# A change to a kernel

A Trainium2 kernel in raw Bass. Each change is traced through the code before it is run; then its result is given, and at the end why.

## The inputs

From the reference program:

~~~python
D_MODEL = 1024
BATCH = 1
SEQ = 512
DEPTH = 2
DEC_BATCH = 1
DEC_SEQ = 64
PAST_LEN = 1024
CHUNK = 64
N_A = DEPTH // 2
N_B = DEPTH - N_A
GROUP = 16
N_GROUPS = D_MODEL // GROUP
P_STATE = 64
HEAD_DIM = 64
V_DIM = 2 * HEAD_DIM
N_HEADS = D_MODEL // V_DIM
D_FF = ((8 * D_MODEL // 3 + 127) // 128) * 128
ROPE_THETA = 10000.0
Q_BLOCK = 128
ALPHA = (2 * DEPTH) ** 0.25
BETA = (8 * DEPTH) ** -0.25
LN_EPS = 1e-5
RMS_EPS = 1e-5
kernel_name = 'yoco_s5_diffattn_streaming_step'
~~~

The reference program's inputs, by name, type and shape:

~~~text
x_prompt: float32 [1, 512, 1024]
x_sample: float32 [1, 64, 1024]
cache_k: float32 [1, 1024, 8, 2, 64]
cache_v: float32 [1, 1024, 8, 128]
state_ssm_re: float32 [1, 1, 64, 64]
state_ssm_im: float32 [1, 1, 64, 64]
ln_g: float32 [2, 3, 1024]
ln_b: float32 [2, 3, 1024]
ffn_w_in: float32 [2, 2, 1024, 5632]
ffn_w_out: float32 [2, 2, 2816, 1024]
ssm_a_re: float32 [1, 64, 64]
ssm_a_im: float32 [1, 64, 64]
ssm_log_dt: float32 [1, 64]
ssm_b_re: float32 [1, 64, 64, 16]
ssm_b_im: float32 [1, 64, 64, 16]
ssm_c_re: float32 [1, 64, 16, 64]
ssm_c_im: float32 [1, 64, 16, 64]
ssm_d: float32 [1, 1024]
ssm_w_glu: float32 [1, 1024, 2048]
attn_w_q: float32 [1, 1024, 1024]
attn_w_kv: float32 [1024, 2048]
attn_lam: float32 [1, 4, 64]
attn_subln_g: float32 [1, 128]
attn_w_o: float32 [1, 1024, 1024]
~~~

## The kernel

This version passes the check below. Parts that the changes do not touch are left out, as marked.

~~~python
import math
from contextlib import ExitStack
import numpy as np
import concourse.bass as bass
from concourse import mybir
F32 = mybir.dt.float32
F32R = mybir.dt.float32r
I32 = mybir.dt.int32
ALU = mybir.AluOpType
ACT = mybir.ActivationFunctionType
AX = mybir.AxisListType
P = 128
# ... lines 13 to 20 left out
HD, NH = 64, 8
# ... lines 22 to 28 left out
NT = (2 * P, T - 2 * P)
# ... lines 30 to 87 left out
LN_TURN = {(0, 0): 0, (1, 0): 1, (0, 1): 2, (2, 0): 3, (1, 1): 4, (2, 1): 5}
# ... lines 89 to 139 left out
def build(nc, x_prompt, x_sample, cache_k, cache_v, state_re, state_im, ln_g, ln_b, w_in, w_out,
# ... lines 141 to 144 left out
    with ctx:
# ... lines 146 to 173 left out
        small = keep("small", [P, 16])
# ... lines 175 to 246 left out
        stz = km("stz", [P, 2, 8])
# ... lines 248 to 407 left out
        def act_in(act, f, h, p, beside=None):
            N = NT[h]
# ... lines 410 to 429 left out
        def dve_in(dve, f, h, p, beside=None):
            N = NT[h]
# ... lines 432 to 474 left out
        def pool_in(pool, f, h, p, beside=None):
            N = NT[h]
# ... lines 477 to 517 left out
        def act_ln(act, ln, h, split=None):
# ... lines 519 to 538 left out
            nc.scalar.activation(rstd[:, 0:N], misc[:, 3, 0:N], ACT.Sqrt, scale=1.0 / D,
                                 bias=small[:, 0:1]).then_inc(ln_sd, 1)
# ... lines 541 to 627 left out
        def act_ln_quick(act, ln, h):
            e, N, A = LN_TURN[ln, h], NT[h], nc.scalar
            q = QUICK.index((ln, h))
            act.wait_ge(ln_mm1, e + 1)
            A.activation(cb[:, 0:N], misc[:, 3, 0:N], ACT.Copy, scale=1.0 / D).then_inc(ln_mean, 1)
            yield
            for d in range(DT):
# ... lines 635 to 637 left out
                A.activation(sqq[d % 4][:, 0:N], r[:, d, CS[h]], ACT.Square).then_inc(ln_sq, 1)
                if d == 3:
                    yield
            A.activation(small[:, 8:9], small[:, 0:1], ACT.Sqrt)
            yield
            act.wait_ge(ln_mm2, e + 1)
            A.activation(rstd[:, 0:N], misc[:, 3, 0:N], ACT.Sqrt, scale=1.0 / D, bias=small[:, 0:1]).then_inc(ln_sd, 1)
            yield from idle(2)
            for d in range(DT):
                col = ln * DT + d
                act.wait_ge(ln_mul, 8 * e + d + 1)
                A.activation(xh[h][:, d, :], r[:, d, CS[h]], ACT.Identity, scale=vec[:, col:col + 1],
                             bias=vec[:, 48 + col:49 + col]).then_inc(xh_ready[h], 1)
                A.activation(r[:, d, CS[h]], r[:, d, CS[h]], ACT.Identity, scale=vec[:, col:col + 1],
# ... lines 652 to 749 left out
        def dve_setup(dve):
            V = nc.vector
            V.memset(ones[:, :], 1.0)
            V.memset(small[:, :], LN_EPS)
# ... lines 754 to 823 left out
        def dve_rest(dve):
# ... lines 825 to 833 left out
            link(dve, V.tensor_scalar(small[:, 3:4], vec[:, 104:105], 1.0 - LAM_INIT, None, ALU.mult))
# ... lines 835 to 885 left out
        def dve_lam(dve):
# ... lines 887 to 893 left out
            link(dve, V.tensor_tensor(small[:, 1:2], X[16][:, 1:2], X[16][:, 0:1], ALU.subtract))
            link(dve, V.tensor_scalar(small[:, 1:2], small[:, 1:2], -LAM_INIT, None, ALU.add))
            link(dve, V.memset(small[0:DEC, 4:5], 1.0))
            link(dve, V.tensor_copy(small[DEC:P, 4:5], small[DEC:P, 1:2]))
# ... lines 898 to 1372 left out
        def dve_glu(dve, h, beside=None):
            N = NT[h]
# ... lines 1375 to 1414 left out
        def dve_rope(dve, key, h, done, dst, beside=None):
            N = NT[h]
# ... lines 1417 to 1556 left out
        ITEMS = 2 * NH
# ... lines 1558 to 1565 left out
        s_sq = sem("o_squares_summed")
# ... lines 1567 to 1573 left out
        z_max = sem("sample_maxima")
        z_exp = sem("sample_exponentials")
# ... lines 1576 to 1593 left out
        def out_bank(it):
            return misc[:, 3 if it + 1 < 2 * ITEMS else 2, 0:P]
# ... lines 1596 to 1612 left out
        def pe_items(pe, part):
            def scores(it):
# ... lines 1615 to 1619 left out
                elif it == ITEMS:
# ... lines 1621 to 1643 left out
            def output(it):
                i, h = ITEM[it]
                pe.wait_ge(s_ptc, it + 1)
                if it % ITEMS == 0:
# ... lines 1648 to 1653 left out
            first = part * ITEMS
            for k in range(ITEMS + 2):
                if k >= 2:
                    transposes(first + k - 2)
                if k < ITEMS:
# ... lines 1659 to 1663 left out
        def dve_items(dve, part):
            V = nc.vector
            def maxima(it):
                i, _ = ITEM[it]
                st = sts[:, it % 4]
                dve.wait_ge(s_sc, it + 1)
                V.reduce_max(st[:, 0:2], misc[:, 0:2, 0:(i + 1) * P], axis=AX.X).then_inc(v_mx, 1)
                dve.wait_ge(v_mx, it + 1)
                V.tensor_scalar(st[:, 2:4], st[:, 0:2], -SCALE, None, ALU.mult).then_inc(s_max, 1)
            def combine(it):
                i, _ = ITEM[it]
                st, e, kn = sts[:, it % 4], ex[part][it % 2], (i + 1) * P
                dve.wait_ge(s_exp, 2 * it + 2)
                V.reciprocal(st[:, 6:8], st[:, 4:6]).then_inc(v_rc, 1)
                dve.wait_ge(v_rc, 2 * it + 1)
                V.scalar_tensor_tensor(out=st[:, 8:9], in0=st[:, 4:5], scalar=small[:, 1:2], in1=st[:, 7:8],
                                       op0=ALU.mult, op1=ALU.mult).then_inc(v_rc, 1)
                dve.wait_ge(v_rc, 2 * it + 2)
                V.scalar_tensor_tensor(out=e[:, 0, 0:kn], in0=e[:, 1, 0:kn], scalar=st[:, 8:9], in1=e[:, 0, 0:kn],
                                       op0=ALU.mult, op1=ALU.add).then_inc(s_pr, 1)
            first = part * ITEMS
            for k in range(ITEMS + 1):
                if k:
                    combine(first + k - 1)
                if k < ITEMS:
                    maxima(first + k)
                yield from idle(2)
        def act_items(act, part):
            A = nc.scalar
            def exps(it):
                i, _ = ITEM[it]
                kn = (i + 1) * P
                act.wait_ge(s_max, it + 1)
                wait(act, s_pt, it - 1)
                for m in range(2):
                    A.activation(ex[part][it % 2][:, m, 0:kn], misc[:, m, 0:kn], ACT.Exp, scale=SCALE,
                                 bias=sts[:, it % 4, 2 + m:3 + m], accum_out=sts[:, it % 4, 4 + m:5 + m]
                                 ).then_inc(s_exp, 1)
            def copied(it):
                i, _ = ITEM[it]
                act.wait_ge(s_pt, it + 1)
                wait(act, s_o, it - 1)
                A.copy(pT[part][it % 2][:, 0:(i + 1) * P], misc[:, 2, 0:(i + 1) * P]).then_inc(s_ptc, 1)
            def evict(it):
                i, h = ITEM[it]
                act.wait_ge(s_o, it + 1)
                A.activation(otok[:, i % 2, h * P:(h + 1) * P], out_bank(it), ACT.Copy,
                             scale=sts[:, it % 4, 6:7]).then_inc(s_oe, 1)
                A.activation(junk[part][:, :], out_bank(it), ACT.Square, scale=sts[:, it % 4, 6:7],
                             accum_out=ssq[:, i * NH + h:i * NH + h + 1]).then_inc(s_sq, 1)
            first = part * ITEMS
            for k in range(ITEMS + 2):
                if k >= 2:
                    copied(first + k - 2)
                yield
                if k < ITEMS:
                    exps(first + k)
                if k >= 2:
                    evict(first + k - 2)
                yield
        def act_roots(act, part):
            act.wait_ge(s_sq, (part + 1) * ITEMS)
            nc.scalar.activation(nrm[:, 0, part * ITEMS:(part + 1) * ITEMS], ssq[:, part * ITEMS:(part + 1) * ITEMS],
                                 ACT.Sqrt, scale=1.0 / P, bias=small[:, 0:1]).then_inc(s_ns, 1)
            yield
        def dve_norms(dve, part):
            dve.wait_ge(s_ns, part + 1)
            dve.wait_ge(s_oe, (part + 1) * ITEMS)
            nc.vector.reciprocal(nrm[:, 1, part * ITEMS:(part + 1) * ITEMS], nrm[:, 0, part * ITEMS:(part + 1) * ITEMS]
                                 ).then_inc(s_nr, 1)
            dve.wait_ge(s_nr, part + 1)
            for i in range(2):
                o3 = otok[:, i].rearrange("p (h e) -> p h e", h=NH)
                col = part * ITEMS + i * NH
                nc.vector.tensor_tensor(o3, o3, nrm[:, 1, col:col + NH].unsqueeze(2).broadcast_to([P, NH, P]),
                                        ALU.mult).then_inc(s_on, 1)
            yield
        def pair_bank(part, pair):
            return 2 if part else pair % 2
        def pe_pair(pe, part, pair):
            pe.wait_ge(s_on, 2 * part + 2)
            if part:
                wait(pe, s_ol, pair)
            elif pair > 1:
                pe.wait_ge(x_ready[0], X_ATT + 2 * (pair - 1))
            for q in range(2):
                for i in range(2):
                    c = (2 * pair + q) * P
                    mm = nc.tensor.transpose(misc[:, pair_bank(part, pair), (2 * q + i) * P:(2 * q + i + 1) * P],
                                             otok[:, i, c:c + P], ident[:])
            mm.then_inc(s_ot, 1)
        def pair_out(part, pair):
            return misc[:, pair_bank(part, pair)].rearrange("p (q n) -> p q n", q=2)
        def act_pair(act, part, pair):
            act.wait_ge(s_ot, 4 * part + pair + 1)
            nc.scalar.activation(xh[part][:, 2 * pair:2 * pair + 2, 0:2 * P], pair_out(part, pair), ACT.Copy,
                                 scale=small[:, 3:4]).then_inc(s_oh if part else xh_ready[0], 1 if part else 2)
        def dve_pair(dve, part, pair):
            if part:
                dve.wait_ge(s_oh, pair + 1)
            else:
                dve.wait_ge(xh_ready[0], X_ATT + 2 * pair + 2)
            nc.vector.scalar_tensor_tensor(out=xl[part][:, 2 * pair:2 * pair + 2, 0:2 * P], in0=pair_out(part, pair),
                                           scalar=small[:, 3:4],
                                           in1=xh[part][:, 2 * pair:2 * pair + 2, 0:2 * P].bitcast(F32),
                                           op0=ALU.mult, op1=ALU.subtract).then_inc(s_ol if part else x_ready[0], 1 if part else 2)
        def pe_sample(pe):
            def scores(h):
                b = h % 2
                pe.wait_ge(z_qs, 2 * h + 2)
                pe.wait_ge(s_kl[b], 16 * (h // 2 + 1))
                if h:
                    pe.wait_ge(z_exp, 2 * h)
                else:
                    pe.wait_ge(s_exp, 4 * ITEMS)
                for c in range(2):
# ... lines 1780 to 1785 stand in the diff
                nc.tensor.matmul(misc[:, 3, 0:DEC], qd[b][:, :], kT[:, h, SEQ:T], start=True, stop=True,
                                 skip_group_check=True).then_inc(z_own, 1)
            def folds(h):
                b = h % 2
                pe.wait_ge(z_w, h + 1)
                if h:
                    pe.wait_ge(z_ptc, 2 * h)
                else:
                    pe.wait_ge(s_sq, 2 * ITEMS)
                wait(pe, s_ol, min(max(h - 1, 0), 4))
                if h + 1 < NH:
                    pe.wait_ge(z_max, h + 2)
                wait(pe, z_fin, h)
                for kt in range(PAST // P):
                    nc.tensor.matmul(misc[:, 2, kt * DEC:(kt + 1) * DEC], exS[b][:, kt * P:(kt + 1) * P], dw[b][:, :],
                                     start=True, stop=True, skip_group_check=True)
                nc.tensor.matmul(misc[:, 3, DEC:2 * DEC], exS[b][:, PAST:PAST + P], dw[b][:, :],
                                 start=True, stop=True, skip_group_check=True).then_inc(z_pt, 1)
            def output(h):
                b = h % 2
                pe.wait_ge(z_ptc, 2 * h + 2)
                pe.wait_ge(s_cv[b], 16 * (h // 2 + 1))
                wait(pe, z_exp, min(2 * h + 4, 2 * NH))
                for kt in range(PAST // P):
                    half = slice(kt % 2 * DEC, kt % 2 * DEC + DEC)
                    nc.tensor.matmul(misc[half, 3, P:2 * P], pTS[b][:, kt * DEC:(kt + 1) * DEC], cv[b][:, kt, :],
                                     start=kt < 2, stop=kt == PAST // P - 1, skip_group_check=True)
                nc.tensor.matmul(misc[0:DEC, 3, P:2 * P], pTS[b][:, PAST // P * DEC:], vtok[:, 4, h * P:(h + 1) * P],
                                 start=False, stop=True, skip_group_check=True).then_inc(z_o, 1)
# ... lines 1815 to 1821 stand in the diff
                if k:
                    output(k - 1)
                if 2 <= k < 6:
                    pe_pair(pe, 1, k - 2)
                yield
            pe.wait_ge(z_fold, 2)
            pe.wait_ge(s_ol, 4)
            for h in range(NH):
                mm = nc.tensor.transpose(misc[:, 0, h * DEC:(h + 1) * DEC], otok_s[:, h * P:(h + 1) * P],
                                         ident[0:DEC, 0:DEC])
            mm.then_inc(s_ot, 1)
            yield
        def dve_sample(dve):
            V = nc.vector
            V.tensor_tensor(fold[:, :], ident[:, 0:DEC], ident[:, DEC:P], ALU.add).then_inc(z_fold, 1)
            V.memset(vtok[DEC:P, 4, :], 0.0)
            def maxima(h):
# ... lines 1839 to 1844 stand in the diff
                dve.wait_ge(z_st, 2 * h + 1)
                V.tensor_tensor(st[:, 2:3], st[:, 0:1], st[:, 1:2], ALU.max).then_inc(z_st, 1)
                dve.wait_ge(z_st, 2 * h + 2)
                V.tensor_scalar(st[:, 3:4], st[:, 2:3], -SCALE, None, ALU.mult).then_inc(z_max, 1)
            def weights(h):
                st = stz[:, h % 2]
                dve.wait_ge(z_exp, 2 * h + 2)
                V.tensor_tensor(st[:, 4:5], st[:, 4:5], st[:, 5:6], ALU.add).then_inc(z_sum, 1)
                dve.wait_ge(z_sum, 3 * h + 1)
                V.reciprocal(st[:, 7:8], st[:, 4:5]).then_inc(z_sum, 1)
                dve.wait_ge(z_sum, 3 * h + 2)
                V.tensor_tensor(st[:, 6:7], st[:, 7:8], small[:, 4:5], ALU.mult).then_inc(z_sum, 1)
                dve.wait_ge(z_sum, 3 * h + 3)
                dve.wait_ge(z_fold, 1)
                wait(dve, z_pt, h - 1)
                V.tensor_scalar(dw[h % 2][:, :], fold[:, :], st[:, 6:7], None, ALU.mult).then_inc(z_w, 1)
            def evict(h):
                dve.wait_ge(z_o, h + 1)
                V.tensor_copy(otok_s[:, h * P:(h + 1) * P], misc[0:DEC, 3, P:2 * P]).then_inc(z_part, 1)
                dve.wait_ge(z_part, h + 1)
                V.tensor_tensor(otok_s[:, h * P:(h + 1) * P], otok_s[:, h * P:(h + 1) * P], misc[DEC:P, 3, P:2 * P],
                                ALU.add).then_inc(z_fin, 1)
# ... lines 1867 to 1874 stand in the diff
                if k == 1:
                    yield from dve_norms(dve, 1)
                else:
                    yield
                if k < NH:
                    weights(k)
                if k:
                    evict(k - 1)
                if 2 <= k < 6:
                    dve_pair(dve, 1, k - 2)
                yield
            dve.wait_ge(s_ns, 3)
            V.reciprocal(nrm[0:DEC, 1, 32:40], nrm[0:DEC, 0, 32:40]).then_inc(s_nr, 1)
            dve.wait_ge(s_nr, 3)
            o3 = otok_s[:, :].rearrange("p (h e) -> p h e", h=NH)
            dve.wait_ge(z_fin, NH)
            V.tensor_tensor(o3, o3, nrm[0:DEC, 1, 32:40].unsqueeze(2).broadcast_to([DEC, NH, P]), ALU.mult
                            ).then_inc(z_fold, 1)
            dve.wait_ge(xh_ready[1], X_ATT + 8)
            V.scalar_tensor_tensor(out=xl[1][:, :, 2 * P:NT[1]], in0=misc[:, 0, :].rearrange("p (h n) -> p h n", h=NH),
                                   scalar=small[:, 3:4], in1=xh[1][:, :, 2 * P:NT[1]].bitcast(F32), op0=ALU.mult,
                                   op1=ALU.subtract).then_inc(x_ready[1], 8)
            yield
        def act_load_k(act, h):
            act.dma_start(kTc[h % 2][:, :], scr_k[h]).then_inc(s_kl[h % 2], 16)
        def act_load_v(act, h):
            act.dma_start(cv[h % 2][:], cache_v[0].rearrange("(a p) h e -> p a h e", p=P)[:, :, h]
                          ).then_inc(s_cv[h % 2], 16)
        def act_sample(act):
            A = nc.scalar
            def exps(h):
                st, b = stz[:, h % 2], h % 2
                act.wait_ge(z_max, h + 1)
                wait(act, z_pt, h - 1)
                A.activation(exS[b][:, 0:PAST], misc[:, 0:2, :].rearrange("p c n -> p (c n)"), ACT.Exp, scale=SCALE,
                             bias=st[:, 3:4], accum_out=st[:, 4:5]).then_inc(z_exp, 1)
                A.activation(exS[b][:, PAST:PAST + DEC], misc[:, 3, 0:DEC], ACT.Exp, scale=SCALE,
                             bias=st[:, 3:4], accum_out=st[:, 5:6]).then_inc(z_exp, 1)
            def copied(h):
                b = h % 2
                act.wait_ge(z_pt, h + 1)
                wait(act, z_o, h - 1)
                A.copy(pTS[b][:, 0:PAST // P * DEC], misc[:, 2, :]).then_inc(z_ptc, 1)
                A.copy(pTS[b][:, PAST // P * DEC:], misc[:, 3, DEC:2 * DEC]).then_inc(z_ptc, 1)
            def evict(h):
                act.wait_ge(z_fin, h + 1)
                A.activation(junk[1][0:DEC, :], otok_s[:, h * P:(h + 1) * P], ACT.Square,
                             accum_out=ssq[0:DEC, 32 + h:33 + h]).then_inc(z_sq, 1)
            for k in range(NH + 1):
                if k == 1:
                    yield from act_roots(act, 1)
                else:
                    yield
                if k:
                    copied(k - 1)
                if k < NH:
                    exps(k)
                if k + 2 < NH:
                    act.wait_ge(z_sc, k + 1)
                    act_load_k(act, k + 2)
                yield
                if k:
                    evict(k - 1)
                    if k + 1 < NH:
                        act_load_v(act, k + 1)
# ... lines 1940 to 1945 stand in the diff
            act.wait_ge(s_ot, 9)
# ... lines 1947 to 1953 stand in the diff
                    pe_pair(pe, 0, pair)
                    yield
            if part:
                return together(pe_items(pe, 1), chained(idle(SAMPLE), pe_sample(pe)))
            return chained(pe_items(pe, 0), idle(4), ends())
        def dve_attn(dve, part):
            def ends():
                for pair in range(4):
                    dve_pair(dve, 0, pair)
                    yield
            if part:
                return together(dve_items(dve, 1), chained(idle(SAMPLE), dve_sample(dve)))
            return chained(dve_items(dve, 0), idle(3), dve_norms(dve, 0), idle(2), ends())
        def act_attn(act, part):
            def ends():
                for pair in range(4):
                    act_pair(act, 0, pair)
                    yield
            def loads():
                act.wait_ge(s_vc, 5)
                for b in range(2):
                    act.wait_ge(s_kst[b], 64)
                    act_load_k(act, b)
                    act_load_v(act, b)
                yield
            if part:
                return together(loads(), act_items(act, 1), chained(idle(SAMPLE), act_sample(act)))
            return chained(act_items(act, 0), act_roots(act, 0), idle(3), ends())
        def pool_attn(pool, part):
            return chained(idle(SAMPLE - 4), pool_stage_s(pool)) if part else idle(0)
        s_yt = sem("y_transposed")
        s_yca = sem("y_rows_copied_act")
        s_yo = sem("y_stored")
        def y_psum():
            return misc[:, 2:4].rearrange("p c n -> p (c n)")
        def pe_y_a(pe):
            for i in TILES_OF[0]:
                wait(pe, s_yca, i)
                for d in range(DT):
                    pe.wait_ge(ln_out, 8 * 10 + d + 1)
                    mm = nc.tensor.transpose(y_psum()[:, d * P:(d + 1) * P], r[:, d, i * P:(i + 1) * P], ident[:])
                mm.then_inc(s_yt, 1)
                yield from idle(4)
        def act_y_a(act):
            for i in TILES_OF[0]:
                yield
                act.wait_ge(s_yt, i + 1)
                nc.scalar.copy(ytok[i][:, :], y_psum()).then_inc(s_yca, 1)
                yield
                act.wait_ge(s_yca, i + 1)
                act.dma_start(y_prompt[0, TT[i][0]:TT[i][0] + P], ytok[i][:, :]).then_inc(s_yo, 16)
                yield from idle(2)
        s_yg = sem("last_norm_loaded")
        s_yb = sem("second_rows_transposed")
        s_yk = sem("second_rows_copied")
        s_ybn = sem("second_rows_stats")
        s_yag = sem("second_rows_moments")
        s_ysd = sem("second_rows_deviation")
        s_yrs = sem("second_rows_scale")
        s_yce = sem("second_rows_centred")
        s_yn = sem("second_rows_normed")
        Y_LAST = 2 * FT + (len(PARTS) - 1) * DT
        def y_rows(i):
            return TT[TILES_OF[1][i]][1]
        def pe_y_b(pe):
            for d in range(DT):
                n = FIRST["out", 3, 1, 2] + d
                pe.wait_ge(drained[n % PSS], n // PSS + 1)
                if d == 0:
                    pe.wait_ge(s_yca, 2)
                    pe.wait_ge(ln_sd, LN_TURN[5, 0] + 1)
                wait(pe, s_yk, 2 * (d - 3))
                for i, tile in enumerate(TILES_OF[1]):
                    t0, rows_ = TT[tile]
                    mm = nc.tensor.transpose(misc[0:rows_, d % 4, i * P:(i + 1) * P], r[:, d, t0:t0 + rows_], ident[:])
                mm.then_inc(s_yb, 1)
                yield
        def act_y_b(act):
            for d in range(DT):
                act.wait_ge(s_yb, d + 1)
# ... lines 2034 to 2039 left out
            nc.scalar.activation(ysd[:, 0, :], yagg[:, :, 1], ACT.Sqrt, bias=small[:, 0:1]).then_inc(s_ysd, 1)
# ... lines 2041 to 2412 left out
~~~

## The check

Each version is built for the chip and then run in the instruction-level simulator with its race detector on. The run must end, and the outputs must be finite and agree with the reference within bounds. A version can fail by a data race, a semaphore race, a deadlock, NaN or inf, wrong values, a read of memory that it has not written, or a refusal by the build. The simulator fills memory that was never written with NaN and refuses most reads of bytes that still belong to an earlier tile. The race detector takes semaphore waits and drains, with what follows from them, as order. Queue order serves between TensorE's matmuls and transposes, except in the row-tile case below; on another engine it does not order a compute instruction's write after an earlier compute instruction's read, whatever the distance. It also counts as data races, when nothing orders them, two engines on one PSUM bank and 32-partition quadrant, reads included; two matmuls from different row tiles of one tiling mode into one bank and quadrant; and two Pool instructions in which different Q7 cores both read or both write the same 16 partitions, the cores being counted from each operand's start partition. A wait on an engine's compute instruction covers its earlier compute instructions. Most reads of SBUF or PSUM bytes last written under another tensor's name are refused, padding included.

## Change 1, to the kernel above

~~~diff
--- before.py
+++ after.py
@@ -1780,6 +1780,8 @@
                     mm = nc.tensor.matmul(misc[:, c, :], qd[b][:, :], kTc[b][:, c * 512:(c + 1) * 512],
                                           start=True, stop=True)
                 mm.then_inc(z_sc, 1)
+            def own_scores(h):
+                b = h % 2
                 if h == 0:
                     pe.wait_ge(s_sq, 2 * ITEMS - 1)
                 wait(pe, z_fin, h - 1)
@@ -1815,7 +1817,11 @@
             for k in range(NH + 1):
                 if k < NH:
                     scores(k)
-                yield
+                if 0 < k < NH:
+                    own_scores(k)
+                yield
+                if k == 0:
+                    own_scores(k)
                 if k:
                     folds(k - 1)
                 yield
@@ -1839,6 +1845,8 @@
                 st = stz[:, h % 2]
                 dve.wait_ge(z_sc, h + 1)
                 V.reduce_max(st[:, 0:1], misc[:, 0:2, :].rearrange("p c n -> p (c n)"), axis=AX.X).then_inc(z_big, 1)
+            def own_maxima(h):
+                st = stz[:, h % 2]
                 dve.wait_ge(z_own, h + 1)
                 V.reduce_max(st[:, 1:2], misc[:, 3, 0:DEC], axis=AX.X).then_inc(z_st, 1)
                 dve.wait_ge(z_big, h + 1)
@@ -1867,8 +1875,11 @@
             for k in range(NH + 1):
                 if k < NH:
                     maxima(k)
+                if 0 < k < NH:
+                    own_maxima(k)
                 yield
                 if k == 0:
+                    own_maxima(k)
                     dve.wait_ge(s_o, 2 * ITEMS)
                     for b in range(2):
                         V.memset(exS[b][:, PAST + DEC:], 0.0)
@@ -1940,6 +1951,7 @@
                 if 2 <= k < 6:
                     act_pair(act, 1, k - 2)
                 yield
+            A.activation(small[:, 9:10], small[:, 0:1], ACT.Sqrt)
             act.wait_ge(z_sq, NH)
             A.activation(nrm[0:DEC, 0, 32:40], ssq[0:DEC, 32:40], ACT.Sqrt, scale=1.0 / P,
                          bias=small[0:DEC, 0:1]).then_inc(s_ns, 1)
@@ -1947,7 +1959,7 @@
             A.activation(xh[1][:, :, 2 * P:NT[1]], misc[:, 0, :].rearrange("p (h n) -> p h n", h=NH), ACT.Copy,
                          scale=small[:, 3:4]).then_inc(xh_ready[1], 8)
             yield
-        SAMPLE = 2 * ITEMS + 2
+        SAMPLE = 2 * ITEMS + 1
         def pe_attn(pe, part):
             def ends():
                 for pair in range(4):
~~~

### Trace

1. The diff, in order.
 - Hunk 1 moves the own-token matmul of PE `scores(h)` into `own_scores(h)`: bank 3, columns 0:64, `z_own`, with the waits on `s_sq` and `z_fin`.
 - Hunk 2 issues `own_scores(k)` beside `scores(k)` for k from 1 to 7, and one segment later for k = 0.
 - Hunks 3 and 4 split DVE `maxima(h)` in the same way: `z_big` stays, while `z_own`, `z_st` and `z_max` move to `own_maxima`.
 - Hunk 5 adds an ACT Sqrt from `small[:, 0:1]` to `small[:, 9:10]`.
 - Hunk 6 lowers `SAMPLE` from 34 to 33 (`ITEMS` = 16).

2. Rounds. The body of `together` is left out; one segment of each child per round, items first, is assumed. ACT items do `copied(k-2)` in round 2k, then `exps(k)` and `evict(k-2)` in round 2k+1. DVE combines in round 2k. The PE yields are partly left out; two per trip fit the rest. The final rounds:
 - Round 32: DVE `combine(31)`, ACT `copied(30)`, PE `transposes(30)`.
 - Round 33: PE `output(30)`, ACT `evict(30)`.
 - Round 34: PE `transposes(31)`, ACT `copied(31)`.
 - Round 35: PE `output(31)`, ACT `evict(31)`.

 The sample stream now starts in round 33 and used to start in 34.

3. Can PE `scores(0)` in round 33 overwrite banks 0 and 1 too early? It waits `s_exp >= 64`. Each item gives 2, so all 32 items have been exponentiated, and `exps(31)` waited `s_max >= 32`, which follows the DVE maximum through `v_mx`. The item readers of both banks are finished. `transposes(31)` goes to bank 2. Closed by `pe.wait_ge(s_exp, 4 * ITEMS)`.

4. Can `own_scores(0)` hit bank 3 while item 30 is still there? `out_bank(30)` is bank 3, since 31 < 32; `out_bank(31)` is bank 2. `pe.wait_ge(s_sq, 31)` needs the square of `evict(30)`, the last reader of bank 3. The later `output(31)` writes bank 2, so it neither collides with the DVE and ACT reads of bank 3 nor clears its bits. Closed.

5. Is there a cycle at the start?
 - PE round 33: `scores(0)` needs `s_exp` 64 (ACT round 31), `s_kl[0]` 16 (loads issued at the start) and `z_qs` 2 from Pool. The body of `pool_stage_s` is left out, so its own waits cannot be tested.
 - DVE round 33: `maxima(0)` needs `z_sc` 1, from that PE step.
 - PE round 34: `transposes(31)` needs the combine of DVE round 32. Then `own_scores(0)` needs `s_sq` 31, from ACT round 33, itself fed by PE `output(30)` in round 33.
 - ACT round 34: `copied(31)`, then `exps(0)` on `z_max` 1.
 - DVE round 34: `own_maxima(0)` gives `z_max` before `dve.wait_ge(s_o, 32)`. That wait needs `output(31)` in PE round 35, which needs `s_ptc` 32, given by `copied(31)` ahead of `exps(0)` in ACT's queue.

 No printed edge closes a loop.

6. Middle trip, h = 3. `scores(3)` waits `z_exp >= 6`, so both exponentials of head 2 have read banks 0, 1 and 3. `own_scores(3)` follows in the same segment and waits `z_fin >= 2`, so the eviction of head 1 is over. Output 1 already waited for `z_ptc` 4, so ACT has copied that head's folds out of bank 3. For h = 1, `z_exp >= 2` protects bank 3, columns 0:64. Last trip, h = 7: `z_exp >= 14` and `z_fin >= 6`; k = 8 calls neither function. The order for k from 1 up is the old one.

7. DVE counts. `own_maxima(h)` raises `z_st` to 2h+1, waits it, raises it to 2h+2, waits it, then gives `z_max` h+1. `z_big` is waited at h+1 inside the same function, so `st[:, 0:1]` has landed. `st` and its slot `h % 2` are defined again, as is `b` on PE. Reuse of slot 0 by head 2 follows DVE's own wait on `z_st` 2, and `z_max` of head 0 is awaited by ACT before its exponentials. Each semaphore keeps one incrementing engine and the same totals: 8, 8, 16 and 8.

8. What passed between ACT instructions has changed. Formerly `exps(0)` came in round 35, after `evict(31)` had waited `s_o >= 32`. Now it comes in round 34, ahead of `evict(31)`. Does its write to `exS[0]` need `output(31)` finished? The only printed hint is the DVE line `dve.wait_ge(s_o, 2 * ITEMS)` before `V.memset(exS[b][:, PAST + DEC:], 0.0)`, which suggests reused storage. If that storage held `ex[1]`, the write is still ordered: `copied(31)` waited `s_pt >= 32`, after PE's last read of `ex[1]`. If it held `pT[1]` or another operand of `output(31)`, nothing printed would order the write. The allocation of `exS` is left out, so the question stays open as a risk and not a demonstrated overlap.

9. Bank 2 after the shift. `evict(31)` reads it in ACT round 35, now behind `exps(0)`, and `folds(0)` waits `s_sq >= 32` before writing it. `act_roots(act, 1)` sits in round 36, behind `evict(31)`; `dve_norms` follows on `s_ns`. Neither starves. `folds(0)` also waits `z_max >= 2`, from `own_maxima(1)` in DVE's third sample segment, in front of `weights(0)`. That maximum needs `own_scores(1)`, which PE issues before `folds(0)`. Satisfied.

10. Early `act_load_k(act, 2)` writes `kTc[0]`. It waits `z_sc >= 1`, raised by the last matmul of `scores(0)`, so the reads of that slot are done. The separated own matmul reads `kT` and `qd[0]`, not `kTc`. Does anything overwrite `qd[0]` sooner, since `z_sc` now fires before `own_scores(0)` rather than just ahead of the own matmul? Even before, `z_sc` fired on the matmul preceding it, so a guard on `z_sc` alone never covered the own read. The actual guard is left out.

11. The added Sqrt. `small` has 16 columns, and its DVE memset wrote column 0; the earlier line writing `small[:, 8:9]` has the same form. Column 9 has no printed reader. The operand is SBUF fp32 and legal for ScalarE. The real Sqrt still waits `z_sq >= 8`.

12. Weighing. Banks, counts and the printed wait graph all close. The riskiest new access is the bank 3 matmul of head 0 beside item 30's eviction, and `pe.wait_ge(s_sq, 2 * ITEMS - 1)` closes it. The residual danger is a data race on `exS[0]` if it shares bytes with an operand of `output(31)`, with a smaller one in Pool's unseen waits. Neither is established by the printed lines, so the forecast is a pass with clear doubt.

Verdict before the run: it passes the check (chance of passing: 60 in 100).

### Result

The version failed with a data race.

~~~text
RaceCondition: Single-core race (core 0)
WRITE(exS0_175) without proper synchronization with prior op READ(vtok_141) which is PE instruction #13498, but this WRITE is only synchronized with PE instructions through #13473.
Prior Instruction I-27716 :  PE Matmult wait:S[o_squares_summed]>=31 out=[dt.float32@misc_set+1024:[[2048, 128], [1, 128]]] in=[dt.float32@vtok_141_set+896:[[5120, 128], [1, 128]], dt.float32@pT1_1_165_set:[[512, 128], [1, 128]]] start_tensor_calc=True stop_tensor_calc=False tile_size=(128, 128) tile_position=(0, 0) 
Current Instruction I-5361 : ACT Activation wait:S[sample_maxima]>=1 out=[dt.float32@exS0_175_set:[[1152, 128], [1, 1024]], dt.float32@stz_150_set+4:[[16, 128], [1, 1]]] in=[dt.float32@misc_set:[[2048, 128], [1, 1024]], dt.float32@stz_150_set+3:[[16, 128], [1, 1]], 0.125, 0] func=ActivationFunctionType.Exp  update:S[sample_exponentials]++1
~~~

## Trying a fix

Step 8 left this open. `exS0` shares bytes with `vtok`, an operand of `output(31)` (PE #13498); the ACT write is ordered only through #13473. `exps(0)` must wait `s_o >= 32`. The DVE memset of `exS` already does, and later heads follow on ACT.

~~~diff
--- before.py
+++ after.py
@@ -1917,4 +1917,6 @@
                 st, b = stz[:, h % 2], h % 2
                 act.wait_ge(z_max, h + 1)
+                if h == 0:
+                    act.wait_ge(s_o, 2 * ITEMS)
                 wait(act, z_pt, h - 1)
                 A.activation(exS[b][:, 0:PAST], misc[:, 0:2, :].rearrange("p c n -> p (c n)"), ACT.Exp, scale=SCALE,
~~~

The 32nd `s_o` increment completes `output(31)`, so all its reads precede the write to `exS[0]`. A deadlock is the main new risk. But in the failing run the first matmul of `output(31)` had already run before `exps(0)`, so neither `copied(31)` nor a PE wait on `z_exp` stands behind that exponential. Left-out allocations could still hide another overlap exposed by the earlier start. Chance of passing: 88 in 100.

The patched version passed the check.

The run confirms that the wait orders head 0's ACT write after `output(31)`; the patched version was not run on a chip. It cures the fault with the order needed and gives up the overlap of `exps(0)` with that output. The early scores, the split and the added Sqrt stay, though no run tested the Sqrt or any other hunk alone. The allocation that lays `exS[0]` over part of `vtok` and the line of `output` that raises `s_o` are left out: the overlap is taken from the message, and the meaning of `s_o` from the waits in `evict`.

## Why change 1 failed

The deciding rule is the check's: a write needs semaphore order after another engine's earlier read of the same bytes. Before the change, `exps(0)` fell in round 35, behind the wait in `evict(31)`. The Trainium skill's architecture page calls unsynced concurrent access to the same memory a real hazard. A chip could be harmed: exponentials could replace operands before the matmul reads them.

The trace in hindsight. Step 8 wrote that "nothing printed would order the write", and step 12 then counted this as a doubt and forecast a pass. The printed `dve.wait_ge(s_o, 2 * ITEMS)`, ahead of `V.memset(exS[b][:, PAST + DEC:], 0.0)`, argued for more: an early write to `exS` already waited for all 32 outputs, while the moved ACT write had no such wait. The patched version gives it one. Step 12 also called the bank 3 matmul of head 0 the riskiest new access; that access was guarded, and the ACT write to `exS[0]` was the one that raced.

Step 9 has one false placement. `own_maxima(1)` comes in DVE's fourth sample segment, after `weights(0)`, not in the third and in front of it. It makes no cycle, since `weights(0)` does not need `folds(0)`.

To carry over. When a round offset moves one stream earlier against another on the same engine, list the waits that each moved instruction used to stand behind. If another engine's write to the same buffer carries an explicit wait, check that the moved write still has an equivalent one.
